# Gated FFN layers around an attention and RWKV mixer and RG-LRU

A Trainium2 kernel in Tile, and a series of changes to it. Each change is traced through the code, then its result is given.

The kernel keeps the residual stream as eight [128, 512] tiles in `self.x` and runs the phases "0A12C3": feed-forward layers, a mixer of attention and RWKV, an RG-LRU block and a final norm. Most matrix products use `mm3`, which takes both operands already split into a rounded high part and a remainder and accumulates three TensorE products in PSUM. Most weights are either loaded and split on chip by `weights`, or split beforehand by `parts_job` into DRAM tiles that `ready` loads back. Buffers rotate by tag: `raw` has four slots, `whi` and `wlo` two each, and PSUM tiles come from `mm` and `aux`. Dependencies between engines and DMAs are derived from the recorded tile accesses, and a tile waits at its first write for a slot of its tag.

## The inputs

The reference program's inputs, by name, type and shape:

~~~text
x: float32 [1, 512, 1024]
norm_ffn: float32 [2, 2, 1024]
ffn_w_gate: float32 [2, 2, 1024, 2816]
ffn_w_up: float32 [2, 2, 1024, 2816]
ffn_w_down: float32 [2, 2, 2816, 1024]
norm_mix: float32 [2, 1024]
ab_w_in: float32 [1, 1024, 3328]
ab_w_out: float32 [1, 1024, 1024]
att_rel_bias: float32 [1, 8, 257]
rwkv_mu: float32 [1, 1792]
rwkv_w0: float32 [1, 512]
rwkv_w_up: float32 [1, 64, 512]
rwkv_a0: float32 [1, 512]
rwkv_a_up: float32 [1, 64, 512]
rwkv_g_up: float32 [1, 128, 512]
rwkv_k_k: float32 [1, 512]
rwkv_k_a: float32 [1, 512]
rwkv_r_k: float32 [1, 8, 64]
rwkv_ln_w: float32 [1, 512]
rwkv_ln_b: float32 [1, 512]
rwkv_v0: float32 [0, 512]
rwkv_v_down: float32 [0, 512, 32]
rwkv_v_up: float32 [0, 32, 512]
c_w_in: float32 [1, 1024, 2560]
c_conv_w: float32 [1, 4, 1280]
c_conv_b: float32 [1, 1280]
c_wa: float32 [1, 10, 128, 128]
c_ba: float32 [1, 1280]
c_wx: float32 [1, 10, 128, 128]
c_bx: float32 [1, 1280]
c_lambda: float32 [1, 1280]
c_w_out: float32 [1, 1280, 1024]
norm_final: float32 [1024]
~~~

## The kernel

This version passes the check below. Parts that the changes do not touch are left out, as marked.

~~~python
from contextlib import ExitStack
import numpy as np
import concourse.bass as bass
import concourse.tile as tile
from concourse import mybir
from concourse.masks import make_identity
from concourse._compat import with_exitstack
F32 = mybir.dt.float32
F32R = mybir.dt.float32r
BF16 = mybir.dt.bfloat16
U32 = mybir.dt.uint32
AF = mybir.ActivationFunctionType
ALU = mybir.AluOpType
AX = mybir.AxisListType
PSUM = bass.MemoryType.PSUM
DRAM = bass.MemoryType.DRAM
P = 128
D = 1024
NT = 512
KD = D // P
DFF = 2816
NF = DFF // P
DR = 1280
NR = DR // P
EPS = 1e-6
PRIO = 200
ORDER = "P0 T0 S0 P1 R0 U0 L2 L1 X0 O0 W0 T1 M0 S1 N0 U1 R1 O1 R2 X1 W1 M1 P2 T2 P3 N1 T3 S2 R3 L3 O2 U2 X2 U3 W2 M2 X3 N2 S3 O3 W3 M3 N3"
IN_ORDER = "D0 D1 K0 D2 V0 N0 M0 R0 K1 N1 D3 V1 M1 G0 R1 K2 N2 G1 K3 V2 M2 N3 M3 R2 R3 V3 G2 G3"
PRE = "Q0 Q1 Q2 B0 L0 Q3"
WARM = 8
FIRST_TWO = 9
FIRST = 256
DECAY = 0.606531
GN_EPS = 64e-5
DOWN_CHUNKS = ((0, 8), (8, 7), (15, 7))
VEC = {}
# ... lines 37 to 44 left out
NVEC = _at
class Trunk:
    def __init__(self, ctx, tc, ins, out, first):
        self.ctx, self.tc, self.nc, self.ins, self.out = ctx, tc, tc.nc, ins, out
        nc = self.nc
        pool = lambda name, bufs, **k: ctx.enter_context(tc.tile_pool(name=name, bufs=bufs, **k))
# ... lines 51 to 59 left out
        warm = self.cp.tile([P, NT], F32, tag="sq", name="warm", bufs=2)
# ... lines 61 to 65 left out
        self.ahead = [
            self.wp.tile([P, 1024], F32, tag="raw", name=self.uid("raw"), bufs=4) for _ in first
        ]
        self.early = len(first)
        self.x = [self.xp.tile([P, NT], F32, tag="x", name=f"x{k}") for k in range(KD)]
        self.vec = self.cp.tile([P, NVEC], F32, name="vec")
        nc.scalar.dma_start(out=self.vec, in_=ins["vec"])
        self.ones = self.cp.tile([P, P], F32, name="ones")
        nc.gpsimd.memset(self.ones, 1.0)
        self.ones_r = self.cp.tile([P, P], F32R, name="ones_r")
        nc.vector.tensor_copy(self.ones_r, self.ones)
        self.ident = self.cp.tile([P, P], F32, name="ident")
        make_identity(nc, self.ident)
        self.eps = self.cp.tile([P, 1], F32, name="eps")
        nc.gpsimd.memset(self.eps, EPS)
        nc.scalar.activation(self.cp.tile([P, 1], F32, name="table"), self.eps, AF.Copy)
# ... lines 82 to 86 left out
    def uid(self, s):
        self.n += 1
        return f"{s}_{self.n}"
    def v(self, name, i=0, n=1):
        c = VEC[name] + i
        return self.vec[:, c : c + n]
    def mm_ps(self, what="mm"):
        return self.mmp.tile([P, NT], F32, tag="mm", name=self.uid(what))
    def aux_ps(self, what="aux"):
        return self.auxp.tile([P, NT], F32, tag="aux", name=self.uid(what))
    def split(self, hi, lo, src, lo_eng=None):
        nc = self.nc
        nc.scalar.activation(hi, src, AF.Copy)
        (lo_eng or nc.vector).tensor_tensor(lo, src, hi.bitcast(F32), ALU.subtract)
    def load(self, src, cols):
        raw = self.wp.tile([P, 1024], F32, tag="raw", name=self.uid("raw"), bufs=4)
        self.nc.sync.dma_start(out=raw[:, :cols], in_=src)
        return raw
    def plan_parts(self, name, shape):
        d = self.dp.tile([*shape, 2, P, 1024], F32, name=f"parts_{name}")
        for i in np.ndindex(*shape):
            self.parts_of[name, i] = d[i]
            self.jobs.append((self.ins[name][i], d[i]))
    def parts_job(self, fp):
        if not self.jobs:
            return
        src, dst = self.jobs.pop(0)
        nc = self.nc
        raw = fp.tile([P, 1024], F32, tag="praw", name=self.uid("praw"), bufs=2)
        hi = fp.tile([P, 1024], F32R, tag="phi", name=self.uid("phi"), bufs=2)
        nc.sync.dma_start(out=raw, in_=src)
        self.split(hi, raw, raw)
        nc.sync.dma_start(out=dst[0], in_=hi.bitcast(F32))
        nc.sync.dma_start(out=dst[1], in_=raw)
    def ready(self, name, *i):
        src = self.parts_of[name, i]
        self.turn ^= 1
        both = []
        for k, tag in enumerate(("raw", "raw") if self.turn else ("whi", "wlo")):
            t = self.wp.tile([P, 1024], F32R, tag=tag, name=self.uid(f"p{tag}"), bufs=4 if self.turn else 2)
            self.nc.sync.dma_start(out=t.bitcast(F32), in_=src[k])
            both.append(t)
        return both
    def weights(self, src, cols, lo_eng=None, at=None):
        nc = self.nc
        raw = self.ahead.pop(0) if self.ahead else self.load(src, cols)
        cuts = [0, FIRST, cols] if self.early else [0, cols]
        self.early = max(self.early - 1, 0)
        hi, lo = at or [
            self.wp.tile([P, 1024], F32R, tag=t, name=self.uid(t), bufs=2) for t in ("whi", "wlo")
        ]
        with self.tc.high_priority(offset=PRIO):
            for a, b in zip(cuts, cuts[1:]):
                self.split(hi[:, a:b], lo[:, a:b], raw[:, a:b], lo_eng)
        return hi, lo
    def mm3(self, ps, ah, al, bh, bl, start, stop):
        mm = self.nc.tensor.matmul
        mm(ps, ah, bh, start=start, stop=False)
        mm(ps, ah, bl, start=False, stop=False)
        mm(ps, al, bh, start=False, stop=stop)
    def norm_begin(self, gain):
        self.last = gain == VEC["norm_final"]
        if not self.last:
            self.xh = self.bp.tile([P, KD, NT], F32R, tag="big", name=self.uid("xh"))
            self.xl = self.bp.tile([P, KD, NT], F32R, tag="big", name=self.uid("xl"))
        self.gain = gain
        self.ss = self.cp.tile([P, NT], F32, tag="ss", name=self.uid("ss"))
    def norm_split(self, k):
        nc = self.nc
        x, g = self.x[k], self.vec[:, self.gain + k : self.gain + k + 1]
        nc.scalar.activation(self.xh[:, k], x, AF.Copy, scale=g)
        nc.vector.scalar_tensor_tensor(
            self.xl[:, k], x, g, self.xh[:, k].bitcast(F32), ALU.mult, ALU.subtract
        )
    def norm_square(self, k, first=False):
        nc = self.nc
        sq = self.cp.tile([P, NT], F32, tag="sq", name=self.uid("sq"), bufs=2) if k else self.ss
        if first:
            nc.gpsimd.tensor_tensor(sq, self.x[k], self.x[k], ALU.mult)
        else:
            nc.scalar.activation(sq, self.x[k], AF.Square)
        if k:
            eng = nc.gpsimd if k < KD - 1 and not first else nc.vector
            eng.tensor_tensor(self.ss, self.ss, sq, ALU.add)
    def norm_tile(self, k):
        if not self.last:
            self.norm_split(k)
        self.norm_square(k)
    def rsqrt(self, out, src, scale, bias):
        nc = self.nc
        nc.scalar.activation(out, src, AF.Sqrt, scale=scale, bias=bias)
        nc.vector.reciprocal(out, out)
    def norm_end(self):
        nc = self.nc
        ps = self.aux_ps("rms")
        parts = [self.cp.tile([P, NT], F32R, tag="sq", name=self.uid("ssp"), bufs=2) for _ in range(2)]
        self.split(*parts, self.ss)
        for i in range(2):
            nc.tensor.matmul(ps, self.ones_r, parts[i], start=i == 0, stop=i == 1)
        self.rs = self.cp.tile([P, NT], F32, tag="rs", name=self.uid("rs"))
        self.rsqrt(self.rs, ps, 1.0 / D, self.eps)
    def ffn(self, li, next_gain):
# ... lines 189 to 191 left out
        with tc.tile_pool(name=f"ffn{li}", bufs=1, reuse_waits="tile") as fp:
            hbig = self.bp.tile([P, 8, NT], F32R, tag="big", name=self.uid("hbig"))
            hh, hl = [], []
            for f in range(NF):
# ... lines 196 to 198 left out
                else:
                    hh.append(fp.tile([P, NT], F32R, name=f"hh{li}_{f}"))
                    hl.append(fp.tile([P, NT], F32R, name=f"hl{li}_{f}"))
            for f in range(NF):
# ... lines 203 to 217 left out
                g = fp.tile([P, NT], F32, tag="g", name=self.uid("g"), bufs=2)
                nc.vector.tensor_tensor(g, pss[0], rs, ALU.mult)
                s = fp.tile([P, NT], F32, tag="s", name=self.uid("s"), bufs=2)
                nc.scalar.activation(s, g, AF.Silu)
                nc.gpsimd.tensor_tensor(s, s, rs, ALU.mult)
                h = fp.tile([P, NT], F32, tag="h", name=self.uid("h"), bufs=2)
                nc.vector.tensor_tensor(h, pss[1], s, ALU.mult)
                self.split(hh[f], hl[f], h)
                for _ in range(1 + (f >= FIRST_TWO) if f else 0):
                    self.parts_job(fp)
            self.norm_begin(next_gain)
            if self.last:
                self.final_begin(fp)
            for m in range(KD - 1 if self.last else KD):
                ps = self.mm_ps("down")
                for f0, nf in DOWN_CHUNKS:
                    wh, wl = self.weights(wd[li, m, :, f0 * P : (f0 + nf) * P], nf * P)
                    for j in range(nf):
                        f = f0 + j
                        c = slice(j * P, (j + 1) * P)
                        self.mm3(ps, wh[:, c], wl[:, c], hh[f], hl[f], f == 0, f == NF - 1)
                x = self.x[m]
                nc.vector.scalar_tensor_tensor(x, ps, 0.5, x, ALU.mult, ALU.add)
                self.norm_tile(m)
                if self.last:
                    self.final_tile(m)
            if self.last:
                self.final_end(fp, wd[li, KD - 1], hh, hl)
            else:
                self.norm_end()
    def proj(self, src, xh, xl):
        wh, wl = self.ready(*src) if isinstance(src, tuple) else self.weights(src, D)
        ps = self.mm_ps("proj")
        for k in range(KD):
            c = slice(k * P, (k + 1) * P)
            self.mm3(ps, wh[:, c], wl[:, c], xh[:, k], xl[:, k], k == 0, k == KD - 1)
        return ps
    def ab(self, next_gain):
        nc, tc = self.nc, self.tc
        xd = self.dp.tile([KD, P, NT], F32, name="xd")
        for k in range(KD):
            nc.sync.dma_start(out=xd[k], in_=self.x[k])
        self.gd = self.dp.tile([4, P, NT], F32, name="gd")
        self.rkvd = self.dp.tile([4, P, NT], F32, name="rkvd")
        ps = self.aux_ps("rst")
        for j in range(4):
            c = slice(j * P, (j + 1) * P)
            nc.tensor.matmul(ps[:, j : j + 1], self.ss[:, c], self.ones[:, 0:1], start=True, stop=True)
        self.rst = self.cp.tile([P, 4], F32, name="rst")
        self.rsqrt(self.rst, ps[:, 0:4], 1.0 / D, self.eps)
        with tc.tile_pool(name="ab", bufs=1, reuse_waits="tile") as rp:
            self.ab_consts(rp)
            self.mt = self.bp.tile([P, 32, P], F32, tag="big", name="mt")
            nc.gpsimd.memset(self.mt, 0.0)
            self.mtd = self.slot("raw").rearrange("p a (b c) -> p (a b) c", c=32)
            with tc.tile_pool(name="ab_in", bufs=1, reuse_waits="tile") as ep:
                self.lora(ep)
                self.dec, self.kv, self.kk, self.vv, self.rr, self.pairs = ({} for _ in range(6))
                step = {
                    "D": lambda p: self.rwkv_decay(p, rp, ep),
                    "K": lambda p: self.pair_k(p, ep),
                    "N": self.pair_norm,
                    "M": self.pair_lmat,
                    "V": lambda p: self.pair_v(p, rp, ep),
                    "R": lambda p: self.pair_r(p, ep),
                    "G": self.pair_bonus,
# ... lines 284 to 286 left out
            with ExitStack() as st:
                scope = lambda n: st.enter_context(tc.tile_pool(name=n, bufs=1, reuse_waits="tile"))
                tp = self.biasp = scope("ab_tri")
                self.xu = tp.tile([P, 32, P], F32, name="xu")
                self.xlo = tp.tile([P, 32, 64], F32, name="xlo")
                nc.gpsimd.memset(self.xu, 0.0)
                nc.gpsimd.memset(self.xlo, 0.0)
                self.z = tp.tile([P, 256], F32, name="z")
                self.z2 = tp.tile([P, NT], F32, name="z2")
                self.qkd = self.dp.tile([4, 2, 2, P, NT], F32, name="qkd")
                self.v_proj(rp)
                with tc.tile_pool(name="ab_inv", bufs=1, reuse_waits="tile") as ip:
# ... lines 299 to 302 left out
                self.tok = self.bp.tile([P, 8, NT], F32, tag="big", name="tok")
                self.probs = self.bp.tile([P, 2, 4, 4, P], F32, tag="big", name="probs")
                self.oa, self.ob = [], []
                self.ak, self.parts, self.rks, self.wkv = {}, {}, {}, {}
                step = {
# ... lines 308 to 310 left out
                    "U": lambda p: self.chunk_solve(p, sp),
                    "X": lambda p: self.chunk_states(p, sp),
                    "R": lambda p: self.output_products(p),
                    "W": lambda p: self.rwkv_out(p, rp, sp),
                    "M": lambda p: self.rwkv_center(p, rp, sp),
                    "N": lambda p: self.rwkv_norm(p, rp),
                    "S": lambda p: self.att_probs(p, ap),
                    "O": lambda p: self.att_out(p, rp),
                }
                for o in ORDER.split():
                    step[o[0]](int(o[1]))
                oa, ob = self.oa, self.ob
                self.x = []
                self.out_part(0, oa, xd)
                self.norm_begin(next_gain)
                self.out_part(1, ob)
                self.norm_end()
    def ab_consts(self, rp):
        nc = self.nc
        self.blk = rp.tile([P, P], F32, name="blk")
        nc.gpsimd.memset(self.blk, 0.0)
        for h in range(2):
            nc.gpsimd.memset(self.blk[64 * h : 64 * h + 64, 64 * h : 64 * h + 64], 1.0)
        self.blk_r = rp.tile([P, P], F32R, name="blk_r")
        nc.vector.tensor_copy(self.blk_r, self.blk)
        self.ident2 = rp.tile([P, 64], F32, name="ident2")
        nc.vector.tensor_copy(self.ident2, self.ident[:, 0:64])
        nc.vector.tensor_copy(self.ident2[64:128], self.ident[64:128, 64:128])
        self.mask = rp.tile([P, 2, P], F32, name="mask")
        nc.gpsimd.memset(self.mask, 1.0)
        for i in range(2):
            nc.gpsimd.affine_select(
                out=self.mask[:, i], in_=self.mask[:, i], pattern=[[1, P]],
                compare_op=ALU.is_ge, fill=0.0, base=i - 1, channel_multiplier=-1,
            )
        self.gneps = rp.tile([P, 1], F32, name="gneps")
        nc.gpsimd.memset(self.gneps, GN_EPS)
        self.omu = rp.tile([P, 14], F32, name="omu")
        nc.vector.tensor_scalar(self.omu, self.v("mu", 0, 14), -1.0, 1.0, ALU.mult, ALU.add)
        self.dcs = rp.tile([P, 4, 3], F32, name="dcs")
    def shifted(self, m, ep, tag):
        nc = self.nc
        ps = self.proj(("rw", m), self.xh, self.xl)
        t = ep.tile([P, NT], F32, tag="pt", name=self.uid("pt"), bufs=2)
        nc.vector.tensor_tensor(t, ps, self.rs, ALU.mult)
        o = ep.tile([P, NT], F32, tag=tag, name=self.uid(tag), bufs=2 if m < 12 else 1)
        nc.scalar.activation(o, t, AF.Copy, scale=self.omu[:, m : m + 1])
        nc.vector.scalar_tensor_tensor(
            o[:, 1:], t[:, : NT - 1], self.v("mu", m), o[:, 1:], ALU.mult, ALU.add
        )
        return o
    def lora(self, ep):
        nc = self.nc
        self.up = ep.tile([P, 2, NT], F32, name="lora_up")
        nc.sync.dma_start(out=self.up, in_=self.ins["lora"])
        self.reset = ep.tile([P, 4, P + 1], F32, name="reset")
        nc.gpsimd.memset(self.reset, 1.0)
        nc.gpsimd.memset(self.reset[:, :, 0:1], 0.0)
        self.wa = self.shifted(12, ep, "lora_wa")
        nc.scalar.activation(self.wa[0:64], self.wa[0:64], AF.Tanh)
        self.gg = self.shifted(13, ep, "lora_g")
        nc.scalar.activation(self.gg, self.gg, AF.Sigmoid)
    def rwkv_decay(self, p, rp, ep):
# ... lines 374 to 376 left out
        keep = lambda s: rp.tile([P, NT], F32, tag="pp", name=f"{s}{p}", bufs=22)
# ... lines 378 to 380 left out
        e = ep.tile([P, 4, P + 1], F32, tag="e", name=self.uid("e"), bufs=4)
# ... lines 382 to 385 left out
        a = ep.tile([P, NT], F32, name=f"a{p}")
# ... lines 387 to 389 left out
        g = ep.tile([P, NT], F32, tag="g", name=self.uid("g"))
# ... lines 391 to 396 left out
        mid = ep.tile([P, 4, 1], F32, tag="mid", name=self.uid("mid"))
# ... lines 398 to 408 left out
    def pair_k(self, p, ep):
        nc = self.nc
        self.kv[p] = k = self.shifted(4 + p, ep, "k")
        self.kk[p] = kk = ep.tile([P, NT], F32, tag="kk", name=self.uid("kk"))
        nc.scalar.activation(kk, k, AF.Square, scale=self.v("k_k", p))
    def pair_norm(self, p):
        nc = self.nc
        kkt, rt, kh, kah, a = self.dec[p]
        k, kk = self.kv[p], self.kk[p]
        ps = self.aux_ps("kkn")
        nc.tensor.matmul(ps, self.blk, kk, start=True, stop=True)
        nc.vector.tensor_scalar(kk, ps, 1e-24, None, ALU.max)
        self.rsqrt(kk, kk, 1.0, 0.0)
        nc.vector.scalar_tensor_tensor(kk, k, self.v("k_k", p), kk, ALU.mult, ALU.mult)
        nc.vector.tensor_tensor(kkt, kk, kkt, ALU.mult)
        nc.vector.scalar_tensor_tensor(kah, kk, -1.0, kah, ALU.mult, ALU.mult)
    def pair_lmat(self, p):
        nc = self.nc
        kkt, rt, kh, kah, k2 = self.dec[p]
        us = slice(8 * p, 8 * p + 8)
        self.products(self.mt[:, us], kah, kkt, 0)
        for q in range(4):
            q = slice(32 * q, 32 * q + 32)
            nc.scalar.activation(self.mtd[q, us], self.mt[q, us, q], AF.Copy)
        nc.vector.scalar_tensor_tensor(k2, k2, 1.0, self.kv[p], ALU.add, ALU.mult)
        nc.gpsimd.tensor_tensor(kh, k2, kh, ALU.mult)
    def pair_v(self, p, rp, ep):
        nc = self.nc
        self.vv[p] = v = self.shifted(8 + p, ep, "vv")
        ps = self.aux_ps("vtr")
        for j in range(4):
            nc.tensor.transpose(ps[:, j * P : (j + 1) * P], v[:, j * P : (j + 1) * P], self.ident)
        vt = rp.tile([P, NT], F32, tag="pp", name=f"vt{p}", bufs=22)
        nc.scalar.activation(vt, ps, AF.Copy)
        self.pairs[p] = (*self.dec[p][:4], vt)
    def pair_r(self, p, ep):
        nc = self.nc
        _, rt, _, _, k2 = self.dec[p]
        self.rr[p] = r = self.shifted(p, ep, "r")
        nc.gpsimd.tensor_tensor(rt, r, rt, ALU.mult)
        nc.vector.scalar_tensor_tensor(r, r, self.v("r_k", p), k2, ALU.mult, ALU.mult)
    def pair_bonus(self, p):
        nc = self.nc
        v, ps = self.vv[p], self.aux_ps("rk_sum")
        nc.tensor.matmul(ps, self.blk, self.rr[p], start=True, stop=True)
        nc.vector.tensor_tensor(v, ps, v, ALU.mult)
        nc.sync.dma_start(out=self.rkvd[p], in_=v)
    def v_proj(self, rp):
        nc = self.nc
        vps = [self.mm_ps("vproj") for _ in range(4)]
        for i in range(4):
            wh, wl = self.ready("av", i)
            for kk in range(2):
                k = 2 * i + kk
                c = slice(kk * NT, (kk + 1) * NT)
                for j in range(4):
                    t = slice(j * P, (j + 1) * P)
                    xh, xl = self.xh[:, k, t], self.xl[:, k, t]
                    mm, s, e = nc.tensor.matmul, k == 0, k == KD - 1
                    mm(vps[j], xh, wh[:, c], start=s, stop=False)
                    mm(vps[j], xh, wl[:, c], start=False, stop=False)
                    mm(vps[j], xl, wh[:, c], start=False, stop=e)
        self.av = []
        for j in range(4):
            t = rp.tile([P, NT], F32, name=f"av{j}")
            nc.vector.tensor_scalar(t, vps[j], self.rst[:, j : j + 1], None, ALU.mult)
            self.av.append(t)
    def qk_proj(self, p):
        nc = self.nc
        for i in range(2):
            ps = self.proj(("qk", p, i), self.xh, self.xl)
            t, hi = (
                self.cp.tile([P, NT], dt, tag="sq", name=self.uid("qk"), bufs=2) for dt in (F32, F32R)
            )
            if i == 0:
                nc.vector.scalar_tensor_tensor(t, ps, 0.125, self.rs, ALU.mult, ALU.mult)
            else:
                nc.vector.tensor_tensor(t, ps, self.rs, ALU.mult)
            self.split(hi, t.bitcast(F32R), t)
            nc.sync.dma_start(out=self.qkd[p, i, 0], in_=hi.bitcast(F32))
            nc.sync.dma_start(out=self.qkd[p, i, 1], in_=t)
        if p == 0:
            self.load_stacks(0)
    def stacked(self, p, i, h, parts):
        t = self.xp.tile([P, NT], F32R, tag="x", name=self.uid("stack"))
        for n, part in enumerate(parts):
            self.nc.sync.dma_start(
                out=t.bitcast(F32)[64 * n : 64 * n + 64], in_=self.qkd[p, i, part, 64 * h : 64 * h + 64]
            )
        return t
    def load_stacks(self, p):
        q = [self.stacked(p, 0, h, (0, 1)) for h in range(2)]
        k = [[self.stacked(p, 1, h, (part, part)) for part in range(2)] for h in range(2)]
        bias = []
        for h in range(2):
            b = self.biasp.tile([P, NT], F32, tag="bias", name=self.uid("bias"), bufs=2)
            self.nc.sync.dma_start(out=b, in_=self.ins["bias"][2 * p + h])
            bias.append(b)
        self.stacks = q, k, bias
    def att_probs(self, p, ap):
# ... lines 509 to 511 left out
        st = ap.tile([P, 2, 4, 2], F32, tag="st", name=self.uid("st"), bufs=2)
# ... lines 513 to 535 left out
    def att_out(self, p, rp):
        nc = self.nc
        hs = [slice(0, 64), slice(64, 128)]
        po = self.mm_ps("att_o")
        pr = self.probs
        for i in range(4):
            for h in range(2):
                ps = self.mm_ps("att_t")
                for j in range(i, 4):
                    t = slice(j * P, (j + 1) * P)
                    nc.tensor.transpose(ps[:, t], pr[:, h, j, i], self.ident)
                nc.scalar.activation(
                    pr[:, h, i:, i], ps[:, i * P :].rearrange("p (j t) -> p j t", t=P), AF.Copy
                )
            for h in range(2):
                nc.tensor.matmul(
                    po[hs[h], i * P :], self.av[i][:, p * P + 64 * h : p * P + 64 * h + 64],
                    pr[:, h, i:, i], start=i == 0, stop=i == 3,
                )
        self.oa.append(self.mixed(rp, po, f"oa{p}"))
    def two(self, rp, name):
        return [rp.tile([P, NT], F32R, tag="pp", name=name + s, bufs=22) for s in "hl"]
    def mixed(self, rp, o, name, parts=None):
        parts = parts or self.two(rp, name)
        self.split(*parts, o)
        return parts
    def head_sums(self, label, parts, src):
        ps = self.aux_ps(label)
        self.split(*parts, src)
        for i in range(2):
            self.nc.tensor.matmul(ps, self.blk_r, parts[i], start=i == 0, stop=i == 1)
        return ps
    def out_part(self, half, parts, xd=None):
        nc = self.nc
        for mp in range(4):
            wh, wl = self.ready("wout", half, mp)
            if half == 0:
                for m in (2 * mp, 2 * mp + 1):
                    t = self.xp.tile([P, NT], F32, tag="x", name=f"xb{m}")
                    nc.sync.dma_start(out=t, in_=xd[m])
                    self.x.append(t)
            for mi in range(2):
                m = 2 * mp + mi
                ps = self.mm_ps("outp")
                for k in range(4):
                    c = slice((4 * mi + k) * P, (4 * mi + k + 1) * P)
                    self.mm3(ps, wh[:, c], wl[:, c], *parts[k], k == 0, k == 3)
                nc.vector.tensor_tensor(self.x[m], ps, self.x[m], ALU.add)
                if half == 1:
                    self.norm_tile(m)
    def base_inverse(self, ip):
        nc = self.nc
        l = ip.tile([P, 32, 32], F32, tag="lblk", name="lblk")
        x = ip.tile([P, 32, 32], F32, name="xblk")
        tmp = ip.tile([P, 16, 16], F32, name="tblk")
        quads = [slice(32 * q, 32 * q + 32) for q in range(4)]
        nc.vector.transpose(l, self.mtd.rearrange("p u t -> p t u"))
        nc.gpsimd.memset(x, 0.0)
        nc.gpsimd.memset(x.rearrange("p a b -> p (a b)")[:, 0 : 1024 : 33], 1.0)
        flat = tmp.rearrange("p a b -> p (a b)")
        for j in range(31):
            n, c = 31 - j, j + 1
            t = flat[:, : n * c].rearrange("p (a b) -> p a b", b=c)
            nc.vector.tensor_tensor(
                t, l[:, j + 1 :, j : j + 1].to_broadcast([P, n, c]),
                x[:, j : j + 1, 0:c].to_broadcast([P, n, c]), ALU.mult,
            )
            nc.vector.tensor_tensor(x[:, j + 1 :, 0:c], x[:, j + 1 :, 0:c], t, ALU.add)
        xl = ip.tile([P, 32, 32], F32, tag="lblk", name="xlblk")
        xu = ip.tile([P, 32, 32], F32, name="xublk")
        nc.vector.transpose(xl.rearrange("p u s -> p s u"), x.rearrange("p i c -> p c i"))
        nc.vector.transpose(xu.rearrange("p u t -> p t u"), x)
        for p in range(4):
            us = slice(8 * p, 8 * p + 8)
            for q in quads:
                if q.start < 96:
                    c = slice(q.start % 64, q.start % 64 + 32)
                    nc.vector.tensor_copy(self.xlo[q, us, c], xl[q, us])
                nc.scalar.activation(self.xu[q, us, q], xu[q, us], AF.Copy)
    def inverse_levels(self, p):
        nc = self.nc
        mm = nc.tensor.matmul
        hs = [slice(0, 64), slice(64, 128)]
        mt, xu, xl = (t[:, 8 * p : 8 * p + 8] for t in (self.mt, self.xu, self.xlo))
        b32 = lambda t: t[:, 0:256].rearrange("p (u b) -> p u b", b=32)
        z = b32(self.z)
        q = [slice(32 * i, 32 * i + 32) for i in range(4)]
        c = [slice(32 * u, 32 * u + 32) for u in range(8)]
        ps = self.aux_ps("lv1z")
        for u in range(8):
            for a in range(0, 4, 2):
                mm(ps[q[a + 1], c[u]], mt[q[a], u, q[a + 1]], xl[q[a], u, q[0]], start=True, stop=True)
        nc.vector.tensor_copy(z[q[1]], b32(ps[q[1]]))
        nc.scalar.activation(z[q[3]], b32(ps[q[3]]), AF.Copy)
        ps = self.aux_ps("lv1l")
        for u in range(8):
            mm(ps[q[1], c[u]], xu[q[1], u, q[1]], z[q[1], u], start=True, stop=True)
        nc.vector.tensor_copy(xl[q[1], :, q[0]], b32(ps[q[1]]))
        ps = self.aux_ps("lv1u")
        for u in range(8):
            for a in range(0, 4, 2):
                mm(ps[q[a], c[u]], z[q[a + 1], u], xu[q[a + 1], u, q[a + 1]], start=True, stop=True)
        nc.vector.tensor_copy(xu[q[0], :, q[1]], b32(ps[q[0]]))
        nc.scalar.activation(xu[q[2], :, q[3]], b32(ps[q[2]]), AF.Copy)
        z2 = self.z2.rearrange("p (u b) -> p u b", b=64)
        half2 = lambda t: t[:, 0:256].rearrange("p (u b) -> p u b", b=64)
        ps = self.aux_ps("lv2z")
        for u in range(8):
            c = slice(u // 2 * 64, u // 2 * 64 + 64)
            mm(ps[hs[u % 2], c], mt[0:64, u, 64:128], xl[0:64, u], start=True, stop=True)
        nc.vector.tensor_copy(z2[64:128, 0::2], half2(ps[0:64]))
        nc.scalar.activation(z2[64:128, 1::2], half2(ps[64:128]), AF.Copy)
        ps = self.aux_ps("lv2u")
        for u in range(8):
            c = slice(u // 2 * 64, u // 2 * 64 + 64)
            mm(ps[hs[u % 2], c], z2[64:128, u], xu[64:128, u, 64:128], start=True, stop=True)
        nc.vector.tensor_copy(xu[0:64, 0::2, 64:128], half2(ps[0:64]))
        nc.scalar.activation(xu[0:64, 1::2, 64:128], half2(ps[64:128]), AF.Copy)
    def slot(self, tag):
        return self.wp.tile(
            [P, 8, P], F32, tag=tag, name=self.uid(f"s3{tag}"), bufs=4 if tag == "raw" else 2
        )
    def products(self, dst, lhs, rhs, i):
        nc = self.nc
        pss = [self.aux_ps("prod") for _ in range(2)]
        for j in range(4):
            t = slice(j * P, (j + 1) * P)
            for h in range(2):
                hs = slice(64 * h, 64 * h + 64)
                nc.tensor.matmul(pss[h][:, t], lhs[hs, t], rhs[hs, t], start=True, stop=True)
        mask = self.mask[:, i : i + 1].bitcast(U32).to_broadcast([P, 4, P])
        out = [dst[:, 4 * h : 4 * h + 4] for h in range(2)]
        for h in range(2):
            nc.vector.copy_predicated(out[h], mask, pss[h].rearrange("p (c t) -> p c t", t=P))
        return out
    def key_products(self, p):
        ak = self.slot("whi")
        self.nc.gpsimd.memset(ak, 0.0)
        kkt, _, kh, _, _ = self.pairs[p]
        self.ak[p] = self.products(ak, kh, kkt, 0)
# ... lines 676 to 709 left out
    def chunk_solve(self, p, sp):
# ... lines 711 to 716 left out
        ug = sp.tile([P, 2, 4, P], F32, tag="ug", name=self.uid("ug"), bufs=2)
# ... lines 718 to 724 left out
    def chunk_states(self, p, sp):
# ... lines 726 to 729 left out
        kt = sp.tile([P, 3, 64], F32, tag="kt", name=self.uid("kt"), bufs=2)
        bd = sp.tile([P, 3, 64], F32, tag="bd", name=self.uid("bd"), bufs=2)
# ... lines 732 to 748 left out
        for j in range(1, 3):
# ... lines 750 to 752 left out
            s = sp.tile([P, 64], F32, tag=f"st{j}", name=self.uid("st"), bufs=2)
# ... lines 754 to 771 left out
    def rwkv_out(self, p, rp, sp):
# ... lines 773 to 778 left out
        g, rkv = (self.xp.tile([P, NT], F32, tag="x", name=self.uid(s)) for s in ("gl", "rkv"))
# ... lines 780 to 786 left out
        rq = sp.tile([P, NT], F32, tag="q", name=self.uid("rq"), bufs=1)[:, P:]
# ... lines 788 to 798 left out
        o = sp.tile([P, NT], F32, tag="o", name=self.uid("o"), bufs=1)
        nc.scalar.activation(o, po, AF.Copy)
        self.wkv[p] = o, g, rkv
    def rwkv_center(self, p, rp, sp):
        nc = self.nc
        o, g, rkv = self.wkv[p]
        q = sp.tile([P, NT], F32, tag="q", name=self.uid("q"), bufs=1)
# ... lines 806 to 819 left out
    def rate(self, cp):
        nc = self.nc
        tile_ = lambda s: cp.tile([P, NR], F32, name=s)
# ... lines 823 to 840 left out
    def rglru(self, next_gain):
        nc, tc = self.nc, self.tc
        with tc.tile_pool(name="rg", bufs=1, reuse_waits="tile") as cp:
            pos, neg = self.rate(cp)
            slot = lambda s, n, dt=F32: cp.tile([P, NT], dt, tag=f"{s}{n}", name=self.uid(s))
            tmp = lambda s, bufs: cp.tile([P, NT], F32, tag=s, name=self.uid(s), bufs=bufs)
            rs_, bxs, ms, gs, yh, yl = [], [], [], [], [], []
            for n in range(NR):
                wr = cp.tile([P, 256], F32, tag="gwr", name=self.uid("gwr"), bufs=2)
                nc.sync.dma_start(out=wr, in_=self.ins["gates"][n])
                wh = cp.tile([P, 256], F32R, tag="gwh", name=self.uid("gwh"), bufs=2)
                wl = cp.tile([P, 256], F32R, tag="gwl", name=self.uid("gwl"), bufs=2)
                self.split(wh, wl, wr)
                ps = self.proj(self.ins["cin"][NR + n], self.xh, self.xl)
                xb = cp.tile([P, NT + 3], F32, tag="xb", name=self.uid("xb"), bufs=2)
                nc.gpsimd.memset(xb[:, 0:3], 0.0)
                nc.vector.tensor_tensor(xb[:, 3:], ps, self.rs, ALU.mult)
                xc = tmp("xc", 2)
                nc.vector.tensor_scalar(
                    xc, xb[:, 0:NT], self.v("conv_w", n), self.v("conv_b", n), ALU.mult, ALU.add
                )
                for w in range(1, 4):
# ... lines 863 to 865 left out
                xch = cp.tile([P, NT], F32R, tag="xch", name=self.uid("xch"), bufs=1)
                xcl = cp.tile([P, NT], F32R, tag="xcl", name=self.uid("xcl"), bufs=1)
                self.split(xch, xcl, xc)
                r, bx = slot("r", n), slot("bx", n)
                for dst, b, c in ((r, "ba", 0), (bx, "bx", P)):
                    ps = self.aux_ps("rggate")
                    c = slice(c, c + P)
                    self.mm3(ps, wh[:, c], wl[:, c], xch, xcl, True, True)
                    nc.scalar.activation(dst, ps, AF.Sigmoid, bias=self.v(b, n))
                nc.gpsimd.tensor_tensor(bx, bx, xc, ALU.mult)
                rs_.append(r)
                bxs.append(bx)
            for n in range(NR):
                ps = self.proj(self.ins["cin"][n], self.xh, self.xl)
                g = slot("g", n)
                nc.vector.tensor_tensor(g, ps, self.rs, ALU.mult)
                gs.append(g)
            for grp in (range(0, 5), range(5, 10)):
                for n in grp:
                    m, a = slot("m", n), rs_[n]
                    nc.scalar.activation(m, a, AF.Tanh, scale=pos[:, n : n + 1])
                    nc.scalar.activation(a, a, AF.Exp, scale=neg[:, n : n + 1])
                    a2 = tmp("a2", 1)
                    nc.scalar.activation(a2, a, AF.Square)
                    nc.vector.tensor_scalar(a2, a2, 1.0, None, ALU.add)
# ... lines 891 to 896 left out
                for n in grp:
                    nc.scalar.activation(gs[n], gs[n], AF.Gelu_apprx_tanh)
                    nc.vector.tensor_tensor(gs[n], gs[n], bxs[n], ALU.mult)
                    h, l = slot("r", n, F32R), slot("m", n, F32R)
                    self.split(h, l, gs[n])
                    yh.append(h)
                    yl.append(l)
            self.norm_begin(next_gain)
            for m in range(KD):
                ps = self.mm_ps("cout")
                for i in range(2):
                    wh, wl = self.weights(self.ins["cout"][m, :, i * 640 : i * 640 + 640], 640)
                    for j in range(5):
                        n = 5 * i + j
                        c = slice(j * P, (j + 1) * P)
                        self.mm3(ps, wh[:, c], wl[:, c], yh[n], yl[n], n == 0, n == NR - 1)
                nc.vector.tensor_tensor(self.x[m], ps, self.x[m], ALU.add)
                self.norm_tile(m)
            self.norm_end()
    def final_begin(self, fp):
        nc = self.nc
        self.fps = {(j, h): self.aux_ps("fin") for j in range(2) for h in range(2)}
        nc.scalar.activation(fp.tile([P, 1], F32, name="table"), self.eps, AF.Sqrt)
    def final_tile(self, m):
        self.nc.vector.tensor_scalar(self.x[m], self.x[m], self.v("norm_final", m), None, ALU.mult)
        for k in range(m - 1, m + (m == KD - 2)):
            for j in range(2 if k >= 0 else 0):
                self.final_transpose(j, k)
    def final_transpose(self, j, k):
        c = slice((k % 4) * P, (k % 4 + 1) * P)
        self.nc.tensor.transpose(
            self.fps[j, k // 4][:, c], self.x[k][:, j * P : (j + 1) * P], self.ident
        )
    def final_end(self, fp, src, hh, hl):
        nc = self.nc
        last = KD - 1
        parts = [
            self.bp.tile([P, 8 * NT], F32R, tag="big", name=self.uid("last")) for _ in range(2)
        ]
        for f0, nf in DOWN_CHUNKS:
            c = slice(f0 * P, (f0 + nf) * P)
            self.weights(src[:, c], nf * P, at=[t[:, c] for t in parts])
        x = self.x[last]
        sq = self.cp.tile([P, NT], F32, tag="sq", name="sq_last", bufs=2)
        for half in range(2):
            t = slice(256 * half, 256 * half + 256)
            js = (2 * half, 2 * half + 1)
            ps = self.mm_ps("down")
            for f in range(NF):
                if half == 1 and f == 16:
                    self.fps.update({(3, h): self.aux_ps("fin") for h in range(2)})
                    for j in js:
                        for k in range(last):
                            self.final_transpose(j, k)
                c = slice(f * P, (f + 1) * P)
                self.mm3(
                    ps[:, :256], *(w[:, c] for w in parts), hh[f][:, t], hl[f][:, t],
                    f == 0, f == NF - 1,
                )
            nc.vector.scalar_tensor_tensor(x[:, t], ps[:, :256], 0.5, x[:, t], ALU.mult, ALU.add)
            nc.scalar.activation(sq[:, t], x[:, t], AF.Square)
            nc.vector.tensor_scalar(x[:, t], x[:, t], self.v("norm_final", last), None, ALU.mult)
            for j in js:
                self.final_transpose(j, last)
            if half == 0:
                self.fps.update({(2, h): self.mm_ps("fin") for h in range(2)})
            ps = self.mm_ps("rst")
            for i, j in enumerate(js):
                c = slice(j * P, (j + 1) * P)
                for s in (self.ss, sq):
                    nc.tensor.matmul(
                        ps[:, i : i + 1], s[:, c], self.ones[:, 0:1], start=s is self.ss, stop=s is sq
                    )
            rst = fp.tile([P, 2], F32, name=self.uid("rstf"))
            self.rsqrt(rst, ps[:, 0:2], 1.0 / D, self.eps)
            for i, j in enumerate(js):
                o = self.wp.tile([P, 1024], F32, tag="raw", name=self.uid("out"), bufs=4)
                r = rst[:, i : i + 1]
                nc.vector.tensor_scalar(o[:, 0:NT], self.fps[j, 0], r, None, ALU.mult)
                nc.scalar.activation(o[:, NT:], self.fps[j, 1], AF.Copy, scale=r)
                nc.sync.dma_start(out=self.out[j * P : (j + 1) * P], in_=o)
@with_exitstack
def trunk_kernel(ctx: ExitStack, tc: tile.TileContext, ins: dict, out: bass.AP, phases="0A12C3"):
    first = {"A": [ins["rw"][12]], "C": [ins["cin"][NR]]}.get(phases[0])
    t = Trunk(ctx, tc, ins, out, first or [ins["gu"][int(phases[0]), 0, s] for s in range(2)])
    gain = lambda ph: VEC["norm_final"] if not ph else (
        VEC["norm_mix"] + 8 * (ph == "C") if ph in "AC" else VEC["norm_ffn"] + 8 * int(ph)
    )
    t.norm_begin(gain(phases[0]))
    for k in range(KD):
        t.norm_split(k)
    for k in range(KD):
        t.norm_square(k, True)
    t.norm_end()
    for i, ph in enumerate(phases):
        if phases[i + 1 : i + 2] == "A":
            for name, shape in (("rw", (14,)), ("qk", (4, 2)), ("av", (4,)), ("wout", (2, 4))):
                t.plan_parts(name, shape)
        nxt = gain(phases[i + 1 : i + 2])
        if ph == "A":
            t.ab(nxt)
        elif ph == "C":
            t.rglru(nxt)
        else:
            t.ffn(int(ph), nxt)
def layout(inputs):
    a = {k: np.asarray(v) for k, v in inputs.items()}
    f = np.ascontiguousarray
    def wmat(w, kt, nt):
        lead = w.shape[:-2]
        c = w.shape[-1] // nt
        w = w.reshape(*lead, kt, P, nt, c)
        return np.moveaxis(np.moveaxis(w, -2, -4), -2, -3).reshape(*lead, nt, P, kt * c)
# ... lines 1010 to 1017 left out
    out["rw"] = f(wmat(w[:, 1536:], KD, 14))
    w = wmat(a["ab_w_out"][0], KD, KD).reshape(4, 2, P, 2, 512)
    out["wout"] = f(w.transpose(3, 0, 2, 1, 4).reshape(2, 4, P, D))
    q, k = np.arange(P)[:, None], np.arange(NT)[None]
    bias = a["att_rel_bias"][0][:, np.clip(q + 3 * P - k, -P, P) + P]
    bias[:, :64, 448:] = -1e30
    out["bias"] = f(bias)
    out["cin"] = f(wmat(a["c_w_in"][0], KD, 2 * NR))
    out["cout"] = f(wmat(a["c_w_out"][0], NR, KD))
    out["gates"] = f(np.concatenate([a["c_wa"][0], a["c_wx"][0]], -1))
    up = np.concatenate([a["rwkv_w_up"][0], a["rwkv_a_up"][0]], 0)
    out["lora"] = f(np.stack([up, a["rwkv_g_up"][0]], 1))
    vec = np.zeros((P, NVEC), np.float32)
    def put(name, arr):
        arr = arr.reshape(-1, P)
        vec[:, VEC[name] : VEC[name] + arr.shape[0]] = arr.T
    put("norm_ffn", a["norm_ffn"])
    put("norm_mix", a["norm_mix"])
# ... lines 1036 to 1043 left out
def kernel(**inputs):
# ... lines 1045 to 1048 left out
    for name, arr in layout(inputs).items():
        arrays[f"in_{name}_dram"] = arr
        aps[name] = nc.dram_tensor(
            f"in_{name}_dram", arr.shape, mybir.dt.from_np(arr.dtype), kind="ExternalInput"
        ).ap()
    out = nc.dram_tensor("out_0_dram", (NT, D), F32, kind="ExternalOutput").ap()
# ... lines 1055 to 1059 left out
~~~

## The check

Each version is built for the chip and then run in the instruction-level simulator with its race detector on. The run must end, and the outputs must be finite and agree with the reference within bounds. A version can fail by a data race (a PSUM bank conflict among them), a semaphore race, a deadlock, NaN or inf, wrong values, a read of memory that it has not written, or a refusal by the build. The simulator fills memory that was never written with NaN and refuses most reads of bytes that still belong to an earlier tile. Tile gives a tile its slot at its first write; tiles of one tag take their slots in the order in which the code first writes them, while other ready work may be reordered; a deadlock over slots is found when the kernel is built.

## Change 1, to the kernel above

~~~diff
--- before.py
+++ after.py
@@ -269,7 +269,6 @@
             self.ab_consts(rp)
             self.mt = self.bp.tile([P, 32, P], F32, tag="big", name="mt")
             nc.gpsimd.memset(self.mt, 0.0)
-            self.mtd = self.slot("raw").rearrange("p a (b c) -> p (a b) c", c=32)
             with tc.tile_pool(name="ab_in", bufs=1, reuse_waits="tile") as ep:
                 self.lora(ep)
                 self.dec, self.kv, self.kk, self.vv, self.rr, self.pairs = ({} for _ in range(6))
@@ -425,11 +424,7 @@
     def pair_lmat(self, p):
         nc = self.nc
         kkt, rt, kh, kah, k2 = self.dec[p]
-        us = slice(8 * p, 8 * p + 8)
-        self.products(self.mt[:, us], kah, kkt, 0)
-        for q in range(4):
-            q = slice(32 * q, 32 * q + 32)
-            nc.scalar.activation(self.mtd[q, us], self.mt[q, us, q], AF.Copy)
+        self.products(self.mt[:, 8 * p : 8 * p + 8], kah, kkt, 0)
         nc.vector.scalar_tensor_tensor(k2, k2, 1.0, self.kv[p], ALU.add, ALU.mult)
         nc.gpsimd.tensor_tensor(kh, k2, kh, ALU.mult)
     def pair_v(self, p, rp, ep):
@@ -585,33 +580,27 @@
                     self.norm_tile(m)
     def base_inverse(self, ip):
         nc = self.nc
-        l = ip.tile([P, 32, 32], F32, tag="lblk", name="lblk")
+        l = ip.tile([P, 32, 32], F32, name="lblk")
         x = ip.tile([P, 32, 32], F32, name="xblk")
-        tmp = ip.tile([P, 16, 16], F32, name="tblk")
+        tmp = ip.tile([P, 32, 32], F32, name="tblk")
         quads = [slice(32 * q, 32 * q + 32) for q in range(4)]
-        nc.vector.transpose(l, self.mtd.rearrange("p u t -> p t u"))
-        nc.gpsimd.memset(x, 0.0)
-        nc.gpsimd.memset(x.rearrange("p a b -> p (a b)")[:, 0 : 1024 : 33], 1.0)
-        flat = tmp.rearrange("p a b -> p (a b)")
-        for j in range(31):
-            n, c = 31 - j, j + 1
-            t = flat[:, : n * c].rearrange("p (a b) -> p a b", b=c)
+        for q in quads:
+            nc.vector.transpose(l[q], self.mt[q, :, q].rearrange("p u t -> p t u"))
+        nc.vector.memset(x, 0.0)
+        nc.vector.memset(x.rearrange("p a b -> p (a b)")[:, 0 : 1024 : 33], 1.0)
+        for i in range(1, 32):
+            t = tmp[:, 0:i, 0:i]
             nc.vector.tensor_tensor(
-                t, l[:, j + 1 :, j : j + 1].to_broadcast([P, n, c]),
-                x[:, j : j + 1, 0:c].to_broadcast([P, n, c]), ALU.mult,
+                t, x[:, 0:i, 0:i].rearrange("p j c -> p c j"),
+                l[:, i : i + 1, 0:i].to_broadcast([P, i, i]), ALU.mult,
             )
-            nc.vector.tensor_tensor(x[:, j + 1 :, 0:c], x[:, j + 1 :, 0:c], t, ALU.add)
-        xl = ip.tile([P, 32, 32], F32, tag="lblk", name="xlblk")
-        xu = ip.tile([P, 32, 32], F32, name="xublk")
-        nc.vector.transpose(xl.rearrange("p u s -> p s u"), x.rearrange("p i c -> p c i"))
-        nc.vector.transpose(xu.rearrange("p u t -> p t u"), x)
-        for p in range(4):
-            us = slice(8 * p, 8 * p + 8)
-            for q in quads:
-                if q.start < 96:
-                    c = slice(q.start % 64, q.start % 64 + 32)
-                    nc.vector.tensor_copy(self.xlo[q, us, c], xl[q, us])
-                nc.scalar.activation(self.xu[q, us, q], xu[q, us], AF.Copy)
+            nc.vector.tensor_reduce(out=x[:, i, 0:i], in_=t, axis=AX.X, op=ALU.add)
+        for q in quads:
+            nc.vector.transpose(self.xu[q, :, q].rearrange("p u t -> p t u"), x[q])
+            nc.vector.transpose(
+                self.xlo[q, :, q.start % 64 : q.start % 64 + 32].rearrange("p u s -> p s u"),
+                x[q].rearrange("p i c -> p c i"),
+            )
     def inverse_levels(self, p):
         nc = self.nc
         mm = nc.tensor.matmul
~~~

The change drops `self.mtd`, transposes directly from `self.mt` and into `self.xu` and `self.xlo`, and computes the base inverse row by row with `tensor_reduce`. Two things are to be checked: whether each row of `x` is summed only from finished rows with matching `l` entries, and whether the strided per-quadrant transposes place every block in the layout `inverse_levels` reads.

Trip `i` forms `t[c, j] = x[j, c] * l[i, j]`: the view `p j c -> p c j` puts `j` innermost, and `l[:, i : i + 1, 0:i]` is broadcast over `c`. `tensor_reduce` along `AX.X` sums over `j` below `i` and writes `x[:, i, 0:i]`. Rows 0 to `i - 1` come from earlier trips, the diagonal from the stride-33 `memset`, and entries right of it stay zero. The tracked accesses to `x` and `tmp` order each reduce after its product. This is forward substitution from finished rows only.

A vector transpose works on 32x32 blocks, as the Trainium skill's Vector engine page states. Block `t` of `self.mt[q, :, q]` gives `l[u, t, s] = mt[s, u, t]`, row `t` and column `s`. Going out, block `i` of `x[q]` lands as `self.xu[c, u, i]`, and the swapped view lands as `self.xlo[i, u, c]`, for all 32 units. The `xlo` column starts are 0, 32, 0, 32. `inverse_levels` reads `xl[q[a], u, q[0]]` in quadrants 0 and 2 and `xl[0:64, u]`, and never quadrant 3. Every diagonal block it reads is in place.

Verdict: it passes the check.

Result: the version passed the check.

## Change 2, on top of change 1

~~~diff
--- before.py
+++ after.py
@@ -452,7 +452,7 @@
         nc = self.nc
         vps = [self.mm_ps("vproj") for _ in range(4)]
         for i in range(4):
-            wh, wl = self.ready("av", i)
+            wh, wl = self.weights(self.ins["av"][i], D, nc.gpsimd)
             for kk in range(2):
                 k = 2 * i + kk
                 c = slice(kk * NT, (kk + 1) * NT)
~~~

The change makes `v_proj` load the `av` weights from the input and split them on chip through `self.weights`, with `nc.gpsimd` computing the low part, instead of calling `ready`. Two things are to be checked: whether the `raw`, `whi` and `wlo` slots this takes are always released in time, and whether `self.ahead`, `self.turn` and the job queue stay right for the other users.

Each `weights` call here takes one `raw` tile through `load`, one `whi` and one `wlo`. The `raw` tile is last read by `split`, and the pair by the 2 x 4 x 3 = 24 matmuls of its trip. In code order that is one live tile against 4, 2 and 2 slots. The four `ready` calls of the version it starts from took in turn two `raw` tiles or one `whi` and one `wlo`, so `whi` and `wlo` are now asked for four times instead of twice, but still one tile at a time, and no new tile outlives its trip. All three tags are DMA targets elsewhere, hence SBUF. The PSUM page of the Trainium skill bars GpSimd from PSUM, which this is not, so `nc.gpsimd` may subtract there.

`self.ahead` starts with two tiles and `self.early` at 2. The down loop of `ffn(0)` alone makes 8 x 3 = 24 `weights` calls, so both are used up and `self.ins["av"][i]` is loaded. Four flips of `self.turn` vanish, an even number. The queue still holds 14 + 8 + 4 + 8 = 34 jobs, and `ffn(0)` pops 8 + 2 x 13 = 34, so the `wout` jobs behind `av` are done.

Verdict: it passes the check.

Result: the version passed the check.

## Change 3, to the kernel above

~~~diff
--- before.py
+++ after.py
@@ -605,13 +605,11 @@
         xu = ip.tile([P, 32, 32], F32, name="xublk")
         nc.vector.transpose(xl.rearrange("p u s -> p s u"), x.rearrange("p i c -> p c i"))
         nc.vector.transpose(xu.rearrange("p u t -> p t u"), x)
-        for p in range(4):
-            us = slice(8 * p, 8 * p + 8)
-            for q in quads:
-                if q.start < 96:
-                    c = slice(q.start % 64, q.start % 64 + 32)
-                    nc.vector.tensor_copy(self.xlo[q, us, c], xl[q, us])
-                nc.scalar.activation(self.xu[q, us, q], xu[q, us], AF.Copy)
+        self.xld, self.xud = xl, xu
+        for q in (0, 1):
+            nc.vector.tensor_copy(self.xlo[quads[q], :, quads[q]], xl[quads[q]])
+        for q in quads:
+            nc.scalar.activation(self.xu[q, :, q], xu[q], AF.Copy)
     def inverse_levels(self, p):
         nc = self.nc
         mm = nc.tensor.matmul
~~~

The change replaces the per-pair copies in `base_inverse` with whole-quadrant copies, writing `self.xlo` for quadrants 0 and 1 and `self.xu` for all four, and stores `xl` and `xu` on `self`. Two things are to be checked: whether every block of `self.xlo` that `inverse_levels` reads holds its base inverse, and whether the whole-quadrant copies into `self.xu` cover all 32 units.

The new loop `for q in (0, 1):` writes `self.xlo` at partitions 0-31, columns 0-31, and at partitions 32-63, columns 32-63. `inverse_levels` still unpacks `xl` from `self.xlo`; the stored `self.xld` is not read there. Its first level runs `for a in range(0, 4, 2)` and multiplies by `xl[q[a], u, q[0]]`, so `a = 2` reads partitions 64-95, columns 0-31. In the printed code that block is written only by `nc.gpsimd.memset(self.xlo, 0.0)`, because the copy after `lv1l` goes to `xl[q[1], :, q[0]]`. It holds finite zeros instead of the base inverse.

In `lv1z` the product in `ps[q[3]]` is then zero, and so is `z[q[3]]`. `lv1u` multiplies that by `xu[q[3], u, q[3]]`, and `xu[q[2], :, q[3]]` receives zeros. `lv2u` carries the gap on through `xu[64:128, u, 64:128]`.

The copies `self.xu[q, :, q]` move 32 partitions, 32 units and 32 columns in each of four quadrants, so the diagonal of `self.xu` is complete. The inverse lacks the block that couples the third and fourth 32 tokens in all 32 units.

Verdict: it gives wrong values.

Result: the version gave wrong values.

~~~text
output 0 (1, 512, 1024): relative error 3.025e-02 (under 2e-2 is asked for); farthest at (0, 102, 445): 7.056364059448242 for 4.846216678619385
~~~
